# A change to a kernel

A Trainium2 kernel in raw Bass. Each change is traced through the code before it is run; then its result is given, and at the end why.

## The inputs

From the reference program:

~~~python
D_MODEL = 1024
BATCH = 1
SEQ = 256
DEPTH = 2
CONV_DIM = D_MODEL // 2
CONV_WIDTH = 31
POOL_WINDOWS = (2, 4, 8, 16)
N_POOL_GROUPS = len(POOL_WINDOWS)
POOL_DIM = D_MODEL // 2
POOL_GROUP_DIM = POOL_DIM // N_POOL_GROUPS
POOL_GROUP_OUT = D_MODEL // N_POOL_GROUPS
IN_SPLITS = (CONV_DIM, 2 * CONV_DIM, 2 * CONV_DIM + POOL_DIM, 2 * CONV_DIM + POOL_DIM + D_MODEL)
IN_COLS = 2 * CONV_DIM + POOL_DIM + 2 * D_MODEL
D_FF = 2816
N_EXPERTS = 8
TOP_K = 2
D_FF_EXPERT = 3584
RMS_EPS = 1e-6
LN_EPS = 1e-5
kernel_name = "hybrid_conv_pool_gated_moe_trunk"
_drawn_inputs = setup_inputs
def setup_inputs(seed: int = 0) -> dict:
    key = jax.random.key(seed)
    ks = iter(jax.random.split(key, 32))
    n_dense = (DEPTH + 1) // 2
    n_moe = DEPTH // 2
    f32 = jnp.float32
    def nrm(shape, scale):
        return jax.random.normal(next(ks), shape, f32) * scale
    def gain(shape):
        return 1.0 + 0.02 * jax.random.normal(next(ks), shape, f32)
    return {
        "x": nrm((BATCH, SEQ, D_MODEL), 1.0),
        "mix_norm": gain((DEPTH, D_MODEL)),
        "w_in": nrm((DEPTH, D_MODEL, IN_COLS), D_MODEL ** -0.5),
        "conv_dw": nrm((DEPTH, CONV_WIDTH, CONV_DIM), CONV_WIDTH ** -0.5),
        "conv_dw_b": nrm((DEPTH, CONV_DIM), 0.02),
        "conv_ln_g": gain((DEPTH, CONV_DIM)),
        "conv_ln_b": nrm((DEPTH, CONV_DIM), 0.02),
        "w_conv_out": nrm((DEPTH, CONV_DIM, D_MODEL), CONV_DIM ** -0.5),
        "w_pool": nrm((DEPTH, N_POOL_GROUPS, POOL_GROUP_DIM, POOL_GROUP_OUT), POOL_GROUP_DIM ** -0.5),
        "pool_scale": gain((DEPTH, D_MODEL)),
        "w_out": nrm((DEPTH, D_MODEL, D_MODEL), D_MODEL ** -0.5),
        "ffn_norm": gain((DEPTH, D_MODEL)),
        "dense_w_gate": nrm((n_dense, D_MODEL, D_FF), D_MODEL ** -0.5),
        "dense_w_up": nrm((n_dense, D_MODEL, D_FF), D_MODEL ** -0.5),
        "dense_w_down": nrm((n_dense, D_FF, D_MODEL), D_FF ** -0.5),
        "router_w": nrm((n_moe, D_MODEL, N_EXPERTS), D_MODEL ** -0.5),
        "moe_w_gate": nrm((n_moe, N_EXPERTS, D_MODEL, D_FF_EXPERT), D_MODEL ** -0.5),
        "moe_w_up": nrm((n_moe, N_EXPERTS, D_MODEL, D_FF_EXPERT), D_MODEL ** -0.5),
        "moe_w_down": nrm((n_moe, N_EXPERTS, D_FF_EXPERT, D_MODEL), D_FF_EXPERT ** -0.5),
        "final_norm": gain((D_MODEL,)),
    }
def setup_inputs(seed=0):
    import zlib
    import numpy as np
    out = dict(_drawn_inputs(seed))
    spreads = {}
    factors = {}
    for name, (base, spread) in spreads.items():
        noise = np.random.default_rng([zlib.crc32(name.encode()), seed]).standard_normal(out[name].shape)
        drawn = base * np.exp(spread * noise) if base else spread * noise
        out[name] = __import__('jax').numpy.asarray(drawn.astype(out[name].dtype))
    for name, factor in factors.items():
        out[name] = (out[name] * factor).astype(out[name].dtype)
    return out
~~~

## The kernel

This version passes the check below. Parts that the changes do not touch are left out, as marked.

~~~python
from contextlib import ExitStack
import numpy as np
import concourse.bass as bass
from concourse import mybir
ALU = mybir.AluOpType
ACT = mybir.ActivationFunctionType
AX_X = mybir.AxisListType.X
F32 = mybir.dt.float32
F32R = mybir.dt.float32r
I32 = mybir.dt.int32
P = 128
UNIT = 2048
# ... lines 13 to 15 left out
OVER = 3
# ... lines 17 to 20 left out
        self.per_item, self.n, self.item = per_item, {}, None
    def at(self, sem, n):
        per = self.per_item.get(sem.name, 0)
        return n if self.item is None or not per else self.item * per + n
    def next(self, sem, step=1):
        self.n[sem.name] = self.n.get(sem.name, 0) + step
        return self.at(sem, self.n[sem.name])
def trunk_kernel(nc, x, mix_norm, w_in, conv_dw, conv_dw_b, conv_ln_g, conv_ln_b, w_conv_out, w_pool, pool_scale,
                 w_out, ffn_norm, dense_w_gate, dense_w_up, dense_w_down, router_w, moe_w_gate, moe_w_up,
                 moe_w_down, final_norm, out):
    _, S, D = x.shape
    L = w_in.shape[0]
    TAPS, CD = conv_dw.shape[1:]
    GROUPS, GD, GO = w_pool.shape[1:]
    FD = dense_w_gate.shape[2]
    E, _, FE = moe_w_gate.shape[1:]
    TB = S // P
    KD = D // P
    CC = CD // P
    N = 512
    PAD = TAPS - 1
    WINDOWS = (2, 4, 8, 16)
    REACH = max(WINDOWS)
# ... lines 44 to 64 left out
    FC = FE // N
    DC = FD // N
# ... lines 67 to 86 left out
    def dense_units():
# ... lines 88 to 95 left out
        last = 4 * (DC - 1)
        return units + half + [column_unit(d, last, c) for c in (0, N)] + row_units(d, 4 * DC, 2)
    MIXER = 2 * 7 + 1 + 2 + 4
    STREAM = mixer_units(0) + dense_units() + mixer_units(1)
    U0 = len(STREAM)
    UI = FC * 6
    assert U0 == 2 * MIXER + 33 and U0 % SPLIT == 0 and UI % SPLIT == 0 and UI % RAW == 0
    def item_units(e):
# ... lines 104 to 106 left out
        for c in range(FC):
            units += slab_units(g, c * N) + slab_units(u, c * N)
            if c:
                units += row_units(d, (c - 1) * 4, 4)
# ... lines 111 to 118 stand in the diff
    ring_order = [(U0 + j) % RAW for j in range(RAW)] + list(range(RAW, PLACES))
    seldom = [place for turn, place in enumerate(ring_order) if turn not in (0, 4)]
    rest = [j for j in range(UI) if j not in OFTEN]
    assert len(rest) % len(seldom) == 0
# ... lines 123 to 139 left out
    for slot in range(PLACES):
        PER_ITEM[f"raw_landed{slot}"] = 16 * item_place.count(slot)
    def where(n, in_loop):
# ... lines 143 to 148 stand in the diff
        def sem(name):
            return ctx.enter_context(nc.semaphore(name))
        vecs = sb("vecs", [P, 56])
        small = sb("small", [P, 16])
        items = sb("items", [P, 8], I32)
        sb("to_512", [P, 16])
# ... lines 155 to 157 left out
        xs = sb("xs", [P, TB, D])
        work = sb("work", [P, TB, D])
        hT_hi = sb("hT_hi", [P, KD, S], F32R)
        hT_lo = sb("hT_lo", [P, KD, S], F32R)
        tokA = sb("tokA", [P, TB, N])
        tokP = sb("tokP", [P, TB, N])
# ... lines 164 to 168 left out
        onehot, spreadT = sb("onehot", [P, TB, P], F32R), sb("spreadT", [P, TB, P], F32R)
        y_hi, y_lo = sb("y_hi", [P, D], F32R), sb("y_lo", [P, D], F32R)
# ... lines 171 to 185 left out
        def carve(*shape):
            n = int(np.prod(shape))
            flat = tap_prod[:, :, :].rearrange("p a b -> p (a b)")[:, carved[0]:carved[0] + n]
            carved[0] += n
            names = "abc"[:len(shape)]
            return flat.rearrange(f"p ({' '.join(names)}) -> p {' '.join(names)}", **dict(zip(names, shape)))
        ones = carve(P)
# ... lines 193 to 198 stand in the diff
        expert = carve(E)
        earlier = carve(E, E)
        over = carve(2, E)
        over_sum = carve(E, E)
        over_sel = carve(OVER, E)
        over_idx = carve(OVER, E)
        over_part = carve(OVER, TB, E)
# ... lines 206 to 218 stand in the diff
        act_lo = cT_lo[:, :].rearrange("p (b f t) -> p b f t", b=TB, f=4)
        late_hi = dT_hi[:, :].rearrange("p (b f t) -> p b f t", b=TB, f=4)
        late_lo = dT_lo[:, :].rearrange("p (b f t) -> p b f t", b=TB, f=4)
# ... lines 222 to 225 left out
        bank = [ctx.enter_context(nc.psum_tensor(f"bank{i}", [P, N], F32)) for i in range(8)]
        piece_landed = [sem(f"piece_landed{i}") for i in range(FIRST * PIECES)]
        raw_landed = [sem(f"raw_landed{i}") for i in range(PLACES)]
        hi_ready, lo_ready, unit_used = sem("hi_ready"), sem("lo_ready"), sem("unit_used")
        x_landed = [sem(f"x_landed{h}") for h in range(2)]
        vecs_landed, taps_landed, rw_landed = sem("vecs_landed"), sem("taps_landed"), sem("rw_landed")
        gain_landed, consts_ready, pool_step = sem("gain_landed"), sem("consts_ready"), sem("pool_step")
        vecT_done, vecs_ready = sem("vecT_done"), sem("vecs_ready")
        tapsT_done, taps_ready = sem("tapsT_done"), sem("taps_ready")
# ... lines 235 to 241 stand in the diff
        gates_ready, gate_p_scaled = sem("gates_ready"), sem("gate_p_scaled")
        uT_done, uT_ready, conv_step = sem("uT_done"), sem("uT_ready"), sem("conv_step")
        prod_ready, prod_added = sem("prod_ready"), sem("prod_added")
        pooled_done, dT_hi_ready, dT_ready = sem("pooled_done"), sem("dT_hi_ready"), sem("dT_ready")
        mean_done, centred, centred_sq, var_done = sem("mean_done"), sem("centred"), sem("centred_sq"), sem("var_done")
        std_ready, normed, silu_conv = sem("std_ready"), sem("normed"), sem("silu_conv")
        cT_ready = sem("cT_ready")
        yp_merged, yc_gated, merged_ready = sem("yp_merged"), sem("yc_gated"), sem("merged_ready")
        silu_ready, act_ready = sem("silu_ready"), sem("act_ready")
        actT_landed, actT_hi, actT_ready = sem("actT_landed"), sem("actT_hi"), sem("actT_ready")
        y_hi_ready, y_ready = sem("y_hi_ready"), sem("y_ready")
# ... lines 253 to 260 stand in the diff
        class MixerBanks:
            def __init__(self, low, high, x0, x1):
                self.low, self.high, self.x = low, high, x0 + x1
# ... lines 264 to 279 left out
        DENSE = DenseBanks(*MIX0.following())
# ... lines 281 to 293 left out
        def _(sp):
# ... lines 295 to 333 left out
            seen.item = None
            sp.wait_ge(tables_ready, 1)
            n_items = sp.value_load(items[0:1, 0:1], min_val=E, max_val=E + OVER)
            with sp.If(n_items > E):
                with sp.Fori(E, n_items) as i:
                    seen.item = i
# ... lines 340 to 349 stand in the diff
            steps = [0]
            def step(ins):
                steps[0] += 1
                ins.then_inc(pool_step, 1)
                pool.wait_ge(pool_step, steps[0])
            step(pool.memset(ident[:, :], 0.0))
            step(pool.affine_select(out=ident[:, :], in_=ident[:, :], compare_op=ALU.not_equal, fill=1.0, base=0,
                                    pattern=[[-1, P]], channel_multiplier=1))
# ... lines 358 to 361 left out
            pool.memset(small[:, 12:13], 0.0).then_inc(consts_ready, 1)
# ... lines 363 to 365 left out
            for g, w in enumerate(WINDOWS):
# ... lines 367 to 370 left out
                for band, cols in ((band_0, P + REACH), (band_1, P)):
                    step(pool.affine_select(out=band[:, g, :], in_=band[:, g, :], compare_op=ALU.is_ge, fill=0.0, base=0,
                                            pattern=[[1, cols]], channel_multiplier=-1))
                    step(pool.affine_select(out=band[:, g, :], in_=band[:, g, :], compare_op=ALU.is_ge, fill=0.0,
                                            base=w - 1, pattern=[[-1, cols]], channel_multiplier=1))
                    step(pool.tensor_tensor(band[:, g, 0:P], band[:, g, 0:P], ident[:, :], ALU.subtract))
            pool.memset(small[:, 12:13], 0.0).then_inc(consts_ready, 1)
            inverse_root()
            def router_constants():
                step(pool.memset(ones[:, :], 1.0))
                step(pool.affine_select(out=before[:, :], in_=ones[:, :], compare_op=ALU.is_gt, fill=0.0, base=0,
                                        pattern=[[1, P]], channel_multiplier=-1))
                step(pool.iota(slot_int[:, :], pattern=[[1, P]], base=0, channel_multiplier=0))
                step(pool.tensor_copy(slot_no[:, :], slot_int[:, :]))
                for e in range(E):
                    pool.memset(rev[:, :, e:e + 1], float(E - e))
                    pool.memset(expert[:, e:e + 1], float(e))
# ... lines 388 to 393 stand in the diff
            for l in range(L):
                for c, first, n, before_this in ADDS:
# ... lines 396 to 399 left out
                    pool.tensor_tensor(conv[:, c, :], part, tap_prod[:, (len(PRODUCTS) * l + n) % PRODS, :],
                                       ALU.add).then_inc(prod_added, 1)
                pool.wait_ge(gain_landed, seen.next(gain_landed, 16))
                pool.wait_ge(gates_ready, seen.next(gates_ready, 2 * TB))
                for h in range(2):
                    for b in range(TB):
                        pool.wait_ge(gates_ready, seen.next(gates_ready))
                        part = gate_p[:, b, h * N:(h + 1) * N]
                        pool.tensor_tensor(part, part, row_gain[:, h * N:(h + 1) * N], ALU.mult).then_inc(gate_p_scaled, 1)
                if l == L - 1:
# ... lines 410 to 438 stand in the diff
            unit = [0]
            def split_to(n):
                while unit[0] < n:
                    u = unit[0]
                    slot, landed, _ = where(u, seen.item is not None)
                    act.wait_ge(raw_landed[slot], seen.at(raw_landed[slot], landed))
                    if u >= SPLIT:
                        act.wait_ge(unit_used, seen.at(unit_used, u - SPLIT + 1))
                    width = unit_width(u)
                    act.activation(w_hi[:, u % SPLIT, 0:width], place[slot][:, 0:width], ACT.Copy).then_inc(hi_ready, 1)
                    unit[0] += 1
            def rstd(b):
                return small[:, 6 + b:7 + b]
# ... lines 452 to 454 left out
            def operand_block(k, dst, gain, block_of):
                scale = 1.0 if gain is None else vecs[:, gain + k:gain + k + 1]
# ... lines 457 to 464 left out
            def tap_products(l, n):
                while prods[0] < len(PRODUCTS) * l + n:
                    c, j = PRODUCTS[prods[0] - len(PRODUCTS) * l]
                    if prods[0] >= PRODS:
                        old_l, old = divmod(prods[0] - PRODS, len(PRODUCTS))
                        act.wait_ge(prod_added, len(ADDS) * old_l + PRODUCT_USED[old])
                    tap = taps[:, l, CC * j + c:CC * j + c + 1]
                    bias = vecs[:, V_CB + CC * l + c:V_CB + CC * l + c + 1] if j == 0 else 0.0
                    act.activation(tap_prod[:, prods[0] % PRODS, :], uT[:, c, j:j + S], ACT.Identity, scale=tap,
                                   bias=bias).then_inc(prod_ready, 1)
                    prods[0] += 1
# ... lines 476 to 509 left out
            def mixer(l, U, M):
# ... lines 511 to 514 left out
                def sigmoid_of_b(i, banks):
                    act.wait_ge(unit_used, seen.at(unit_used, U + 2 + 2 * i))
                    for b in range(TB):
                        act.activation(tokA[:, b, i * S:(i + 1) * S], bank[banks[b]][:, S:2 * S], ACT.Sigmoid,
                                       scale=rstd(b)).then_inc(sig_ready, 1)
                def u_columns(i):
                    act.wait_ge(uT_done, seen.next(uT_done))
                    act.activation(uT[:, 2 * i:2 * i + 2, PAD:], bank[M.u[i]][:, :].rearrange("p (c t) -> p c t", c=2),
                                   ACT.Copy).then_inc(uT_ready, 1)
# ... lines 524 to 528 left out
                tap_products(l, 7)
                if l == 0:
# ... lines 531 to 558 stand in the diff
                tap_products(l, 46)
                split_to(U + 15)
# ... lines 561 to 565 left out
                for i in range(2):
                    act.wait_ge(pooled_done, seen.next(pooled_done))
                    act.activation(dT_hi[:, 2 * i * S:2 * (i + 1) * S], bank[M.pooled[i]][:, :], ACT.Copy).then_inc(dT_hi_ready, 1)
                act.wait_ge(var_done, seen.next(var_done))
                act.activation(ln_std[:, :], bank[M.var][:, 0:S], ACT.Sqrt, bias=small[:, 13:14]).then_inc(std_ready, 1)
# ... lines 571 to 616 left out
            for k in (0, 1, 4, 5):
                if k % 2 == 0:
                    act.wait_ge(xT_done, seen.next(xT_done, 1 if k == 0 else 2))
                g = V_FFN + KD + k
                act.activation(hT[:, k, :], bank[R_X[k // 2]][:, (k % 2) * S:(k % 2 + 1) * S], ACT.Copy,
                               scale=vecs[:, g:g + 1]).then_inc(routerT_act, 1)
            act.wait_ge(x_ready, seen.next(x_ready, 2 * TB))
            for b in range(TB):
                sum_of_squares(b)
            act.wait_ge(logitsT_done, 1)
# ... lines 627 to 637 stand in the diff
                        act.wait_ge(tokT_landed, seen.next(tokT_landed))
# ... lines 639 to 652 stand in the diff
            act.wait_ge(diff_ready, seen.next(diff_ready))
# ... lines 654 to 675 stand in the diff
                    act.activation(tokA[:, 0, :], bank[0][:, :], ACT.Silu).then_inc(silu_ready, 1)
                split_to(U0 + UI - 1)
# ... lines 678 to 686 stand in the diff
        def _(dve):
            seen = Seen(PER_ITEM)
            unit = [0]
            steps = [0]
            def step(ins):
                steps[0] += 1
                ins.then_inc(dve_step, 1)
                dve.wait_ge(dve_step, steps[0])
            def split_to(n):
                while unit[0] < n:
                    u = unit[0]
                    dve.wait_ge(hi_ready, seen.at(hi_ready, pieces(u + 1)))
# ... lines 699 to 703 left out
            def rstd(b):
                return small[:, 6 + b:7 + b]
# ... lines 706 to 708 left out
            def operand_block(k, hi, lo, gain, block_of):
                scale = 1.0 if gain is None else vecs[:, gain + k:gain + k + 1]
# ... lines 711 to 901 left out
            def router_operand(k):
                if k % 2 == 0:
                    dve.wait_ge(xT_done, 2 * L * KD // 2 + k // 2 + 1)
                g = V_FFN + KD + k
                dve.tensor_scalar(hT[:, k, :], bank[R_X[k // 2]][:, (k % 2) * S:(k % 2 + 1) * S], vecs[:, g:g + 1], None,
                                  ALU.mult).then_inc(routerT_dve, 1)
            router_operand(2)
            router_operand(3)
            add_to_x(1, MIX1.out, all_of(U0))
            router_operand(6)
# ... lines 912 to 918 stand in the diff
            LG = bank[1][:, 0:TB * E].rearrange("p (b e) -> p b e", b=TB)
            dve.wait_ge(logits_done, seen.next(logits_done))
            def best(values, v, sel):
                step(dve.tensor_reduce(pair[:, v, :], values, AX_X, ALU.max))
                for b in range(TB):
                    ins = dve.scalar_tensor_tensor(route[:, CAND, b, :], values[:, b, :], pair[:, v, b:b + 1], rev[:, b, :],
                                                   ALU.is_equal, ALU.mult)
                step(ins)
                step(dve.tensor_reduce(pair[:, 2, :], r(CAND), AX_X, ALU.max))
                step(dve.tensor_tensor(r(sel), rev[:, :, :], per_e(pair[:, 2, :]), ALU.is_equal))
            best(LG, 0, SEL1)
# ... lines 930 to 941 stand in the diff
            slots, combs = table(slot_of, 1, E), table(comb_of, 1, E)
            dve.wait_ge(rank_done, seen.next(rank_done))
            dve.wait_ge(mask_ready, 1)
            step(dve.scalar_tensor_tensor(r(POS), bank[3][:, 0:TB * E].rearrange("p (b e) -> p b e", b=TB), -NOWHERE,
                                          r(MASK), ALU.add, ALU.mult))
            step(dve.tensor_scalar(slots, r(POS), NOWHERE, None, ALU.add))
            def gather_matrix(column):
# ... lines 949 to 956 stand in the diff
            step(dve.tensor_tensor(over_sum[:, :, :], earlier[:, :, :], over[:, 0, :].unsqueeze(1).to_broadcast([P, E, E]), ALU.mult))
            step(dve.tensor_reduce(over[:, 1, :], over_sum[:, :, :], AX_X, ALU.add))
            step(dve.tensor_reduce(over_val[:, N_OVER, 0:1], over[:, 0, :], AX_X, ALU.add))
            dve.tensor_scalar(items[:, 0:1], over_val[:, N_OVER, 0:1], float(E), None, ALU.add)
            for k in range(OVER):
                ins = dve.scalar_tensor_tensor(over_sel[:, k, :], over[:, 1, :], float(k), over[:, 0, :], ALU.is_equal, ALU.mult)
# ... lines 963 to 968 left out
            def overflow_sums(values):
                for k in range(OVER):
                    ins = dve.tensor_tensor(over_part[:, k, :, :], values, over_sel[:, k, :].unsqueeze(1).to_broadcast([P, TB, E]), ALU.mult)
# ... lines 972 to 991 left out
            def rest_of_result():
                for h in range(2):
                    part = slice(h * N, (h + 1) * N)
                    dve.wait_ge(y_hi_ready, seen.next(y_hi_ready))
                    dve.tensor_tensor(y_lo[:, part], bank[4 + h][:, :], y_hi[:, part].bitcast(F32), ALU.subtract).then_inc(y_ready, 1)
            def add_scattered(b, column, banks):
                for h in range(2):
                    dve.wait_ge(scatter_done, seen.next(scatter_done))
                    part = xs[:, b, h * N:(h + 1) * N]
                    dve.scalar_tensor_tensor(part, bank[banks[h]][:, :], comb_of[:, bass.ds(column * TB + b, 1)], part,
                                             ALU.mult, ALU.add).then_inc(scatter_added, 1)
            def item_hidden_lo(slot=0):
                dve.wait_ge(actT_hi, seen.next(actT_hi))
# ... lines 1005 to 1040 stand in the diff
            dve.wait_ge(gain_landed, 16 * (L + 1))
            for b in range(TB):
                dve.wait_ge(sumsq_ready, seen.next(sumsq_ready))
                dve.tensor_scalar(small[:, 2 + b:3 + b], small[:, b:b + 1], 1.0 / D, RMS_EPS, ALU.mult, ALU.add).then_inc(meansq_ready, 1)
            for b in range(TB):
                dve.wait_ge(rstd_ready, seen.next(rstd_ready))
                dve.scalar_tensor_tensor(xs[:, b, :], xs[:, b, :], rstd(b), row_gain[:, :], ALU.mult,
                                         ALU.mult).then_inc(result_ready, 1)
        @block.tensor
        def _(pe):
# ... lines 1051 to 1055 left out
            def slab(U, a_hi, a_lo, banks, fresh=None, amid=None, between=None):
                for j in range(2):
# ... lines 1058 to 1060 left out
                    for b, dst in enumerate(banks):
                        for kk in range(4):
# ... lines 1063 to 1067 left out
                            last = product(dst, a_hi[:, k, b * P:(b + 1) * P], a_lo[:, k, b * P:(b + 1) * P],
# ... lines 1069 to 1075 left out
            def rows(U, units, a_hi, a_lo, dst, start, stop, between=None):
                for j in range(units):
                    pe.wait_ge(lo_ready, seen.at(lo_ready, pieces(U + j + 1)))
                    s = (U + j) % SPLIT
                    for b in range(len(dst)):
                        for kk in range(2):
                            for h in range(2):
                                w = slice(kk * D + h * N, kk * D + (h + 1) * N)
                                last = product(bank[dst[b][h]][:, :], a_hi(2 * j + kk, b), a_lo(2 * j + kk, b),
# ... lines 1085 to 1224 left out
            def last_rows(h):
                s = (U + 32) % SPLIT
                for b in range(TB):
                    for kk in range(2):
                        w = slice(kk * D + h * N, kk * D + (h + 1) * N)
                        last = product(bank[DENSE.out[h][b]][:, :], late_hi[:, b, kk, :], late_lo[:, b, kk, :],
# ... lines 1231 to 1243 left out
            for k in range(KD):
# ... lines 1245 to 1250 left out
                last = nc.tensor.matmul(bank[0][0:E, 0:S], rw[:, k, :], hT[:, k, :], start=k == 0, stop=k == KD - 1)
            last.then_inc(logitsT_done, 1)
            pe.wait_ge(logT_ready, 1)
            for b in range(TB):
                last = nc.tensor.transpose(bank[1][:, b * E:(b + 1) * E], logT[:, b * P:(b + 1) * P], ident[0:E, 0:E])
            last.then_inc(logits_done, 1)
            pe.wait_ge(consts_ready, 3)
            pe.wait_ge(mask_ready, seen.next(mask_ready))
            MASK = 4
            mask = route[:, MASK, :, :]
            nc.tensor.matmul(bank[3][:, 0:TB * E], before[:, :], mask.rearrange("p b e -> p (b e)"), start=True, stop=False)
# ... lines 1262 to 1278 stand in the diff
                    last.then_inc(tokT_landed, 1)
            def spread_transposes():
# ... lines 1281 to 1297 stand in the diff
                for c in range(FC):
                    g = U0 + max(0, 6 * c - 2)
                    if c:
                        pe.wait_ge(silu_ready, seen.at(silu_ready, dense_silu + c))
# ... lines 1302 to 1326 stand in the diff
        "w_out", "ffn_norm", "dense_w_gate", "dense_w_up", "dense_w_down", "router_w", "moe_w_gate", "moe_w_up",
        "moe_w_down", "final_norm"]
_OUTS = [((1, 256, 1024), "float32")]
# ... lines 1330 to 1346 left out
~~~

## The check

Each version is built for the chip and then run in the instruction-level simulator with its race detector on. The run must end, and the outputs must be finite and agree with the reference within bounds. A version can fail by a data race, a semaphore race, a deadlock, NaN or inf, wrong values, a read of memory that it has not written, or a refusal by the build. The simulator fills memory that was never written with NaN and refuses most reads of bytes that still belong to an earlier tile.

## Change 1, to the kernel above

~~~diff
--- before.py
+++ after.py
@@ -111,8 +111,8 @@
         return units + row_units(d, (FC - 1) * 4, 4)
     unit_width = lambda n: UNIT if n >= U0 else STREAM[n][0] * STREAM[n][1]
     PER_ITEM = dict(hi_ready=UI, lo_ready=UI, unit_used=UI, silu_ready=FC, act_ready=FC,
-                    actT_landed=FC, actT_hi=FC, actT_ready=FC, y_hi_ready=2, y_ready=2, onehot_ready=1,
-                    spreadT_landed=1, spreadT_ready=1, scatter_done=4, scatter_added=4, gather_done=2, rows_ready=2,
+                    actT_landed=FC, actT_hi=FC, actT_ready=FC, onehot_ready=1, index_done=1, index_ready=1,
+                    current_ready=1, y_scaled=2, scattered=16, rows_landed=16,
                     tokT_landed=2, tokT_hi_ready=KD, tokT_ready=KD)
     PLACES = RAW + 3
     OFTEN = {p: turn for turn, first in ((0, 0), (4, 4)) for p in (first, first + 9, first + 17, first + 25, first + 34)}
@@ -143,6 +143,8 @@
         if not in_loop:
             return place_of[n], landed_at[n], unit_before[n]
         return place_of[n], landed_at[n], unit_before[n + UI] - UI
+    xn_rows = nc.dram_tensor("xn_rows", [S, D], F32).ap()
+    sums = nc.dram_tensor("sums", [S + P, D], F32).ap()
     with ExitStack() as ctx:
         def sb(name, shape, dt=F32):
             return ctx.enter_context(nc.sbuf_tensor(name, shape, dt))
@@ -193,6 +195,7 @@
         before = carve(P)
         slot_no = carve(P)
         slot_int = carve(P).bitcast(I32)
+        row_no = carve(TB)
         logT = carve(S)[0:E, :]
         route = carve(8, TB, E)
         rev = carve(TB, E)
@@ -206,13 +209,18 @@
         over_val = carve(4, OVER)
         over_col = carve(OVER, TB)
         pair = carve(8, TB)
+        token = sb("token", [P, TB, 4], F32R)
+        found = sb("found", [P, 4])
+        next_rows, current_row = sb("next_rows", [P, 2], I32), sb("current_row", [P, 1], I32)
         slot_of = sb("slot_of", [P, TABLE * TB])
         comb_of = sb("comb_of", [P, TABLE * TB])
         vec_rows = work[:, 0, 0:P]
         tap_rows = work[:, 0, P:3 * P].rearrange("p (l c) -> p l c", l=L)
         sq = work[:, 1, :]
+        SLOT_ROW, MINUS_SLOT_ROW, NEXT_SHARE, SHARE = (small[:, i:i + 1] for i in range(8, 12))
+        xn = [t[:, :, :].rearrange("p b n -> p (b n)") for t in (tokA, tokP)]
         junk, tok_rows = gate_c[:, 0, :], gate_p[:, 0, :]
-        xn_hi, xn_lo = (t[:, :, :].rearrange("p (b k) s -> p b (k s)", b=TB) for t in (hT_hi, hT_lo))
+        y_rows = junk
         hT = work[:, :, :].rearrange("p b (k s) -> p (b k) s", s=S)
         ln_std, ln_rstd = sq[:, 0:S], sq[:, S:2 * S]
         act_hi = cT_hi[:, :].rearrange("p (b f t) -> p b f t", b=TB, f=4)
@@ -235,7 +243,7 @@
         result_ready, out_stored = sem("result_ready"), sem("out_stored")
         sumsq_ready, meansq_ready, rstd_ready = sem("sumsq_ready"), sem("meansq_ready"), sem("rstd_ready")
         first_xT_done = sem("first_xT_done")
-        xn_ready, xT_done, hT_hi_ready, hT_ready = sem("xn_ready"), sem("xT_done"), sem("hT_hi_ready"), sem("hT_ready")
+        xT_done, hT_hi_ready, hT_ready = sem("xT_done"), sem("hT_hi_ready"), sem("hT_ready")
         x_ready, dve_step = sem("x_ready"), sem("dve_step")
         left_done = sem("left_done")
         sig_ready, u_ready, p_ready = sem("sig_ready"), sem("u_ready"), sem("p_ready")
@@ -253,8 +261,10 @@
         routerT_act, routerT_dve, logitsT_done, logT_ready = sem("routerT_act"), sem("routerT_dve"), sem("logitsT_done"), sem("logT_ready")
         logits_done, diff_ready, probs_ready = sem("logits_done"), sem("diff_ready"), sem("probs_ready")
         mask_ready, rank_done, total_done, tables_ready = sem("mask_ready"), sem("rank_done"), sem("total_done"), sem("tables_ready")
-        xn_hi_ready = sem("xn_hi_ready")
-        onehot_ready, gather_done, rows_ready = sem("onehot_ready"), sem("gather_done"), sem("rows_ready")
+        xn_ready, xn_stored, x_stored = sem("xn_ready"), sem("xn_stored"), sem("x_stored")
+        onehot_ready, index_done, index_ready = sem("onehot_ready"), sem("index_done"), sem("index_ready")
+        found_ready, current_ready, y_scaled = sem("found_ready"), sem("current_ready"), sem("y_scaled")
+        scattered, rows_landed, sums_landed = sem("scattered"), sem("rows_landed"), sem("sums_landed")
         tokT_landed, tokT_hi_ready, tokT_ready = sem("tokT_landed"), sem("tokT_hi_ready"), sem("tokT_ready")
         spreadT_landed, spreadT_ready = sem("spreadT_landed"), sem("spreadT_ready")
         scatter_done, scatter_added = sem("scatter_done"), sem("scatter_added")
@@ -340,10 +350,32 @@
                     e = sp.value_load(items[0:1, bass.ds(i - (E - 1), 1)], min_val=0, max_val=E - 1)
                     for j, unit in enumerate(item_units(e)):
                         load(U0 + j, unit)
+            sp.wait_ge(scattered, n_items * 16)
+            for b in range(TB):
+                sp.dma_start(xs[:, b, :], sums[b * P:(b + 1) * P, :]).then_inc(sums_landed, 16)
             for b in range(TB):
                 sp.wait_ge(result_ready, b + 1)
                 sp.dma_start(out[0, b * P:(b + 1) * P, :], xs[:, b, :]).then_inc(out_stored, 16)
             sp.wait_ge(out_stored, 16 * TB)
+        def run_items(eng, seen, unit, item):
+            base = dict(seen.n)
+            item(0)
+            for name, n in seen.n.items():
+                assert n - base.get(name, 0) in (0, PER_ITEM.get(name, 0)), name
+            def loop_body(i):
+                seen.n = dict(base)
+                seen.item, unit[0] = i, U0
+                item(i)
+            with eng.Fori(1, E) as i:
+                loop_body(i)
+            seen.item = None
+            eng.wait_ge(tables_ready, 1)
+            n_items = eng.value_load(items[0:1, 0:1], min_val=E, max_val=E + OVER)
+            with eng.If(n_items > E):
+                with eng.Fori(E, n_items) as i:
+                    loop_body(i)
+            seen.n, seen.item = dict(base), n_items
+            return n_items
         @block.gpsimd
         def _(pool):
             seen = Seen(PER_ITEM)
@@ -388,6 +420,10 @@
                     if e:
                         pool.memset(earlier[:, e, 0:e], 1.0)
                     pool.memset(earlier[:, e, e:E], 0.0)
+                step(pool.iota(slot_int[:, 0:TB], pattern=[[P, TB]], base=0, channel_multiplier=1))
+                step(pool.tensor_copy(row_no[:, :], slot_int[:, 0:TB]))
+                step(pool.tensor_scalar(SLOT_ROW, row_no[:, 0:1], float(S), None, ALU.add))
+                pool.tensor_scalar(MINUS_SLOT_ROW, SLOT_ROW, -1.0, None, ALU.mult)
                 pool.memset(slot_of[:, :], NOWHERE)
                 step(pool.memset(comb_of[:, :], 0.0))
                 pool.memset(small[:, 12:13], 0.0).then_inc(consts_ready, 1)
@@ -410,29 +446,25 @@
                     router_constants()
                 for _ in range(2 if l == 0 else 1):
                     inverse_root()
+            def fetch_rows():
+                pool.indirect_dma_start(tok_rows, None, xn_rows, bass.IndirectOffsetOnAxis(ap=next_rows[:, 1:2], axis=0),
+                                        bounds_check=S - 1).then_inc(rows_landed, 16)
+            def item(i):
+                pool.wait_ge(y_scaled, seen.next(y_scaled, 2))
+                pool.wait_ge(x_stored, 16 * TB)
+                pool.indirect_dma_start(sums, bass.IndirectOffsetOnAxis(ap=current_row[:, 0:1], axis=0), y_rows, None,
+                                        bounds_check=S + P - 1, compute_op=ALU.add).then_inc(scattered, 16)
+                pool.wait_ge(index_ready, seen.next(index_ready))
+                pool.wait_ge(xn_stored, 16 * TB)
+                fetch_rows()
+            pool.wait_ge(index_ready, seen.next(index_ready))
+            pool.wait_ge(xn_stored, 16 * TB)
+            fetch_rows()
+            run_items(pool, seen, [0], item)
             for b in range(TB):
                 pool.wait_ge(meansq_ready, seen.next(meansq_ready))
                 pool.tensor_tensor(small[:, 6 + b:7 + b], small[:, 2 + b:3 + b], small[:, 4 + b:5 + b],
                                    ALU.pow).then_inc(rstd_ready, 1)
-        def run_items(eng, seen, unit, item):
-            base = dict(seen.n)
-            item(0)
-            for name, n in seen.n.items():
-                assert n - base.get(name, 0) in (0, PER_ITEM.get(name, 0)), name
-            def loop_body(i):
-                seen.n = dict(base)
-                seen.item, unit[0] = i, U0
-                item(i)
-            with eng.Fori(1, E) as i:
-                loop_body(i)
-            seen.item = None
-            eng.wait_ge(tables_ready, 1)
-            n_items = eng.value_load(items[0:1, 0:1], min_val=E, max_val=E + OVER)
-            with eng.If(n_items > E):
-                with eng.Fori(E, n_items) as i:
-                    loop_body(i)
-            seen.n, seen.item = dict(base), n_items
-            return n_items
         @block.scalar
         def _(act):
             seen = Seen(PER_ITEM)
@@ -531,28 +563,28 @@
                     act.dma_start(row_gain[:, :], pool_scale[0:1, :].to_broadcast([P, D])).then_inc(gain_landed, 16)
                     act.dma_start(rw[:, :, :], router_w[0].rearrange("(k p) e -> p k e", p=P)).then_inc(rw_landed, 16)
                 split_to(U + 6)
-                tap_products(l, 8)
+                tap_products(l, 10)
                 sigmoid_of_b(1, M.high)
                 split_to(U + 7)
                 u_columns(1)
-                tap_products(l, 11)
+                tap_products(l, 14)
                 split_to(U + 8)
-                tap_products(l, 15)
+                tap_products(l, 18)
                 gate_half(U + 6, 0, M.low)
                 split_to(U + 9)
-                tap_products(l, 20)
+                tap_products(l, 22)
                 split_to(U + 10)
-                tap_products(l, 24)
+                tap_products(l, 27)
                 gate_half(U + 8, 1, M.high)
                 split_to(U + 11)
-                tap_products(l, 29)
+                tap_products(l, 31)
                 split_to(U + 12)
-                tap_products(l, 33)
+                tap_products(l, 36)
                 gate_half(U + 10, 2, M.low)
                 split_to(U + 13)
-                tap_products(l, 38)
+                tap_products(l, 40)
                 split_to(U + 14)
-                tap_products(l, 42)
+                tap_products(l, 44)
                 act.wait_ge(unit_used, seen.at(unit_used, U + 12))
                 for b in range(TB):
                     act.activation(tokP[:, b, :], bank[M.high[b]][:, :], ACT.Copy, scale=rstd(b)).then_inc(p_ready, 1)
@@ -627,11 +659,12 @@
             act.activation(logT[:, :], bank[0][0:E, 0:S], ACT.Copy).then_inc(logT_ready, 1)
             act.wait_ge(rstd_ready, seen.next(rstd_ready))
             for b in range(TB):
-                act.activation(xn_hi[:, b, :], xs[:, b, :], ACT.Copy, scale=rstd(b)).then_inc(xn_hi_ready, 1)
-            def gathered_rows():
-                for h in range(2):
-                    act.wait_ge(gather_done, seen.next(gather_done))
-                    act.activation(tok_rows[:, h * N:(h + 1) * N], bank[6 + h][:, :], ACT.Copy).then_inc(rows_ready, 1)
+                act.activation(xn[b], xs[:, b, :], ACT.Copy, scale=rstd(b)).then_inc(xn_ready, 1)
+            act.wait_ge(xn_ready, TB)
+            for b in range(TB):
+                act.dma_start(xn_rows[b * P:(b + 1) * P, :], xn[b]).then_inc(xn_stored, 16)
+            for b in range(TB):
+                act.dma_start(sums[b * P:(b + 1) * P, :], xs[:, b, :]).then_inc(x_stored, 16)
             def gathered_hi():
                 for k in range(KD):
                     if k % 4 == 0:
@@ -639,14 +672,13 @@
                     g = V_FFN + KD + k
                     act.activation(tokT_hi[:, k, :], bank[6 + k // 4][:, (k % 4) * P:(k % 4 + 1) * P], ACT.Copy,
                                    scale=vecs[:, g:g + 1]).then_inc(tokT_hi_ready, 1)
-            def result_of_item():
+            def rows_of_item():
                 act.wait_ge(unit_used, seen.at(unit_used, U0))
+                act.wait_ge(current_ready, seen.next(current_ready))
+                if seen.item is not None:
+                    act.wait_ge(scattered, seen.at(scattered, 0))
                 for h in range(2):
-                    act.activation(y_hi[:, h * N:(h + 1) * N], bank[4 + h][:, :], ACT.Copy).then_inc(y_hi_ready, 1)
-            def scatter_matrix():
-                act.wait_ge(spreadT_landed, seen.next(spreadT_landed))
-                act.activation(spreadT[:, :, :], bank[3][:, 0:TB * P].rearrange("p (b t) -> p b t", b=TB),
-                               ACT.Copy).then_inc(spreadT_ready, 1)
+                    act.activation(y_rows[:, h * N:(h + 1) * N], bank[4 + h][:, :], ACT.Copy, scale=SHARE).then_inc(y_scaled, 1)
             def item_hidden_hi(slot=0):
                 act.wait_ge(actT_landed, seen.next(actT_landed))
                 act.activation(act_hi[:, slot, :, :], bank[2][:, :].rearrange("p (f t) -> p f t", f=4), ACT.Copy).then_inc(actT_hi, 1)
@@ -654,22 +686,18 @@
             act.activation(pair[:, 4, :], pair[:, 3, :], ACT.Sigmoid).then_inc(probs_ready, 1)
             act.activation(pair[:, 5, :], pair[:, 3, :], ACT.Sigmoid, scale=-1.0).then_inc(probs_ready, 1)
             split_to(U0 + 3)
-            seen.next(gather_done, 2)
+            act.wait_ge(xn_stored, 16 * TB)
             used_before = TB * (DC + 1)
             def item(i):
                 split_to(U0 + 1)
                 gathered_hi()
                 split_to(U0 + 3)
-                result_of_item()
+                rows_of_item()
                 for c in range(FC):
                     g = U0 + max(0, 6 * c - 2)
                     split_to(g + 4)
                     if c:
                         item_hidden_hi()
-                    if c == 3:
-                        scatter_matrix()
-                    if c == 5:
-                        gathered_rows()
                     split_to(g + 5)
                     act.wait_ge(unit_used, seen.at(unit_used, g + 2))
                     act.wait_ge(act_ready, seen.at(act_ready, used_before + c))
@@ -678,9 +706,12 @@
                 item_hidden_hi(1)
                 split_to(U0 + UI)
             run_items(act, seen, unit, item)
-            result_of_item()
+            act.wait_ge(unit_used, seen.at(unit_used, U0))
+            for h in range(2):
+                act.activation(y_hi[:, h * N:(h + 1) * N], bank[4 + h][:, :], ACT.Copy).then_inc(y_hi_ready, 1)
+            seen.item = None
             for b in range(TB):
-                act.wait_ge(scatter_added, seen.at(scatter_added, 2 * (b + 1)))
+                act.wait_ge(scatter_added, 2 * (b + 1))
                 act.activation(junk, xs[:, b, :], ACT.Square, accum_out=small[:, b:b + 1]).then_inc(sumsq_ready, 1)
                 act.wait_ge(sumsq_ready, seen.next(sumsq_ready))
         @block.vector
@@ -912,7 +943,6 @@
             router_operand(7)
             mean_squares()
             dve.wait_ge(consts_ready, 3)
-            dve.memset(spreadT[:, :, :].bitcast(F32), 0.0)
             per_e = lambda v: v.unsqueeze(2).to_broadcast([P, TB, E])
             CAND, SEL1, LG2, SEL2, MASK, POS, T1, T2 = range(8)
             r = lambda i: route[:, i, :, :]
@@ -930,12 +960,9 @@
             step(dve.scalar_tensor_tensor(r(LG2), r(SEL1), -3.0e38, LG, ALU.mult, ALU.add))
             best(r(LG2), 1, SEL2)
             dve.tensor_tensor(r(MASK), r(SEL1), r(SEL2), ALU.add).then_inc(mask_ready, 1)
-            def xn_rest(b):
-                dve.wait_ge(xn_hi_ready, seen.next(xn_hi_ready))
-                return dve.scalar_tensor_tensor(xn_lo[:, b, :], xs[:, b, :], rstd(b), xn_hi[:, b, :].bitcast(F32), ALU.mult,
-                                                ALU.subtract)
+            dve.tensor_copy(token[:, :, 0], row_no[:, :])
+            dve.tensor_scalar(token[:, :, 1], row_no[:, :], 0.0, 1.0, ALU.mult, ALU.add)
             dve.wait_ge(rstd_ready, seen.next(rstd_ready))
-            xn_rest(0)
             step(dve.tensor_tensor(pair[:, 2, :], pair[:, 0, :], pair[:, 1, :], ALU.subtract))
             dve.tensor_tensor(pair[:, 3, :], pair[:, 2, :], small[:, 6:8], ALU.mult).then_inc(diff_ready, 1)
             table = lambda t, i, n: t[:, i * TB:(i + n) * TB].rearrange("p (i b) -> p b i", b=TB)
@@ -949,8 +976,22 @@
                 for b in range(TB):
                     ins = dve.tensor_scalar(onehot[:, b, :], slot_no[:, :], slot_of[:, bass.ds(column * TB + b, 1)], None, ALU.is_equal)
                 return ins
-            gather_matrix(1)
-            xn_rest(1).then_inc(onehot_ready, 1)
+            gather_matrix(1).then_inc(onehot_ready, 1)
+            def shares(column):
+                part = comb_of[:, bass.ds(column * TB, TB)]
+                step(dve.tensor_copy(token[:, :, 2], part))
+                return dve.tensor_tensor(token[:, :, 3], part, token[:, :, 2].bitcast(F32), ALU.subtract)
+            def slot_rows():
+                dve.tensor_scalar(next_rows[:, 1:2], found[:, 0:1], 0.0, None, ALU.add)
+                step(dve.scalar_tensor_tensor(found[:, 1:2], found[:, 1:2], MINUS_SLOT_ROW, SLOT_ROW, ALU.mult, ALU.add))
+                dve.tensor_tensor(next_rows[:, 0:1], found[:, 0:1], found[:, 1:2], ALU.add).then_inc(index_ready, 1)
+            def read_found(n):
+                dve.wait_ge(index_done, seen.next(index_done))
+                step(dve.tensor_copy(found[:, 0:n], bank[3][:, 0:n]))
+            def next_share():
+                dve.tensor_tensor(NEXT_SHARE, found[:, 2:3], found[:, 3:4], ALU.add)
+            read_found(2)
+            slot_rows()
             N_OVER, HAS, SHIFT, INDEX = range(4)
             dve.wait_ge(total_done, 1)
             step(dve.tensor_scalar(over[:, 0, :], bank[2][:, 0:E], float(P), None, ALU.is_gt))
@@ -1005,36 +1046,45 @@
                 dve.tensor_tensor(act_lo[:, slot, :, :], bank[2][:, :].rearrange("p (f t) -> p f t", f=4),
                                   act_hi[:, slot, :, :].bitcast(F32), ALU.subtract).then_inc(actT_ready, 1)
             combination_table()
-            for h in range(2):
-                dve.wait_ge(gather_done, h + 1)
-                dve.tensor_copy(tok_rows[:, h * N:(h + 1) * N], bank[6 + h][:, :]).then_inc(rows_ready, 1)
+            dve.wait_ge(tables_ready, 1)
+            shares(1).then_inc(onehot_ready, 1)
+            dve.tensor_scalar(current_row[:, 0:1], SLOT_ROW, 0.0, None, ALU.add)
+            dve.memset(SHARE, 0.0).then_inc(current_ready, 1)
+            read_found(4)
+            next_share()
             split_to(U0 + 3)
             def item(i):
                 split_to(U0 + 1)
                 gathered_lo()
                 split_to(U0 + 3)
-                rest_of_result()
                 for c in range(FC):
                     g = U0 + max(0, 6 * c - 2)
                     split_to(g + 4)
                     if c:
                         item_hidden_lo()
-                    if c == 2:
-                        add_scattered(1, i, (6, 7))
                     if c == 3:
-                        dve.wait_ge(spreadT_landed, seen.next(spreadT_landed))
-                        gather_matrix(i + 2).then_inc(onehot_ready, 1)
+                        dve.wait_ge(scattered, seen.next(scattered, 16))
+                        dve.tensor_copy(SHARE, NEXT_SHARE)
+                        dve.tensor_copy(current_row[:, 0:1], next_rows[:, 0:1]).then_inc(current_ready, 1)
+                        gather_matrix(i + 2)
+                        shares(i + 2).then_inc(onehot_ready, 1)
                     split_to(g + (5 if c == 0 else 6 if c == FC - 1 else 7))
                     dve.wait_ge(silu_ready, seen.next(silu_ready))
                     dve.wait_ge(unit_used, seen.at(unit_used, g + 4))
                     dve.tensor_tensor(tokP[:, 0, :], bank[1][:, :], tokA[:, 0, :], ALU.mult).then_inc(act_ready, 1)
-                    if c == 1:
-                        add_scattered(0, i, (6, 7))
+                    if c == 4:
+                        read_found(4)
+                        next_share()
+                        slot_rows()
                 split_to(U0 + UI - 1)
                 item_hidden_lo(1)
                 split_to(U0 + UI)
             n_items = run_items(dve, seen, unit, item)
+            gather_matrix(n_items).then_inc(onehot_ready, 1)
+            dve.wait_ge(spreadT_landed, 1)
+            dve.tensor_copy(spreadT[:, :, :], bank[3][:, 0:TB * P].rearrange("p (b t) -> p b t", b=TB)).then_inc(spreadT_ready, 1)
             rest_of_result()
+            dve.wait_ge(sums_landed, 16 * TB)
             add_scattered(0, n_items, (6, 7))
             add_scattered(1, n_items, (0, 1))
             seen.item = None
@@ -1262,17 +1312,14 @@
             nc.tensor.matmul(bank[3][:, E:2 * E], ones[:, :], mask[:, 0, :], start=False, stop=True).then_inc(rank_done, 1)
             nc.tensor.matmul(bank[2][:, 0:E], ones[:, :], mask[:, 0, :], start=True, stop=False)
             nc.tensor.matmul(bank[2][:, 0:E], ones[:, :], mask[:, 1, :], start=False, stop=True).then_inc(total_done, 1)
-            def gather():
+            def find_rows(n):
                 pe.wait_ge(onehot_ready, seen.next(onehot_ready))
+                for b in range(TB):
+                    last = nc.tensor.matmul(bank[3][:, 0:n], onehot[:, b, :], token[:, b, 0:n], start=b == 0, stop=b == TB - 1)
+                last.then_inc(index_done, 1)
+            def gathered_transposes():
+                pe.wait_ge(rows_landed, seen.next(rows_landed, 16))
                 for h in range(2):
-                    for b in range(TB):
-                        for part in (xn_hi, xn_lo):
-                            last = nc.tensor.matmul(bank[6 + h][:, :], onehot[:, b, :], part[:, b, h * N:(h + 1) * N],
-                                                    start=b == 0 and part is xn_hi, stop=b == TB - 1 and part is xn_lo)
-                    last.then_inc(gather_done, 1)
-            def gathered_transposes():
-                for h in range(2):
-                    pe.wait_ge(rows_ready, seen.next(rows_ready))
                     for k in range(4):
                         last = nc.tensor.transpose(bank[6 + h][:, k * P:(k + 1) * P], tok_rows[:, (4 * h + k) * P:(4 * h + k + 1) * P],
                                                    ident[:, :])
@@ -1281,17 +1328,16 @@
                 for b in range(TB):
                     last = nc.tensor.transpose(bank[3][:, b * P:(b + 1) * P], onehot[:, b, :].bitcast(F32), ident[:, :])
                 last.then_inc(spreadT_landed, 1)
-            def scatter(b, banks, after=False):
+            def scatter(b, banks):
                 for h in range(2):
                     if b == 0:
                         pe.wait_ge(y_ready, seen.next(y_ready))
-                    elif after:
-                        pe.wait_ge(scatter_added, seen.next(scatter_added))
                     part = slice(h * N, (h + 1) * N)
                     nc.tensor.matmul(bank[banks[h]][:, :], spreadT[:, b, :], y_hi[:, part], start=True, stop=False)
                     nc.tensor.matmul(bank[banks[h]][:, :], spreadT[:, b, :], y_lo[:, part], start=False,
                                      stop=True).then_inc(scatter_done, 1)
-            gather()
+            find_rows(2)
+            find_rows(4)
             gathered_transposes()
             dense_silu = TB * (DC + 1)
             def item(i):
@@ -1302,25 +1348,20 @@
                     slab(g, tokT_hi, tokT_lo, low[:1], fresh=tokT_ready if c == 0 else None,
                          between=(lambda: hidden_transposes(1, 4, (2,))) if c else None)
                     slab(g + 2, tokT_hi, tokT_lo, low[1:])
-                    if c == 1:
-                        scatter(0, (6, 7))
-                    if c == 2:
-                        spread_transposes()
                     if c == 4:
-                        pe.wait_ge(scatter_added, seen.next(scatter_added, 2))
-                        pe.wait_ge(spreadT_ready, seen.next(spreadT_ready))
-                        gather()
+                        find_rows(4)
                     if c == 5:
                         gathered_transposes()
                     if c:
                         pe.wait_ge(actT_ready, seen.next(actT_ready))
                         rows(g + 4, 2, hidden(act_hi), hidden(act_lo), [(4, 5)], c == 1, False,
                              between=(lambda: hidden_transposes(1, 4, (2,))) if c == FC - 1 else None)
-                    if c == 1:
-                        scatter(1, (6, 7), after=True)
                 pe.wait_ge(actT_ready, seen.next(actT_ready))
                 rows(U0 + UI - 2, 2, lambda f, b: act_hi[:, 1, f, :], lambda f, b: act_lo[:, 1, f, :], [(4, 5)], False, True)
             run_items(pe, seen, [0], item)
+            pe.wait_ge(onehot_ready, seen.next(onehot_ready))
+            spread_transposes()
+            pe.wait_ge(spreadT_ready, 1)
             scatter(0, (6, 7))
             scatter(1, (0, 1))
 _INS = ["x", "mix_norm", "w_in", "conv_dw", "conv_dw_b", "conv_ln_g", "conv_ln_b", "w_conv_out", "w_pool", "pool_scale",
~~~

### Trace

1. The hunks in order.
- `PER_ITEM`: drops the y, spread, scatter and gather entries; adds `index_done`, `index_ready`, `current_ready` (1 each), `y_scaled` 2, `scattered` 16, `rows_landed` 16. `dve_step` is not listed.
- DRAM tensors `xn_rows` [256, 1024] and `sums` [384, 1024].
- `row_no` carved; `token`, `found`, `next_rows`, `current_row` added; `small[:, 8:12]` named; `xn` aliases `tokA`/`tokP`; `y_rows` aliases `junk`.
- Two hunks rename and add semaphores.
- SP reloads `xs` from `sums` after `scattered`; `run_items` moves up.
- Pool: row constants, an indirect gather into `tok_rows`, an accumulating scatter into `sums`.
- ScalarE: larger `tap_products` counts, stores of `xn` and `xs`, `rows_of_item`, a new tail.
- VectorE: `token`, `shares`, `slot_rows`, `read_found`, new work at `c == 3` and `c == 4`, a new tail.
- TensorE: `find_rows` into bank 3 replaces `gather`; in-loop scatters go.

2. Do the per-item counts balance? Item i computes waits as `i * per + n`.
- `onehot_ready`: VectorE raises 2 before the items and 1 per item; TensorE waits 1, 2, then 3 + i; the tail waits n_items + 3 and `gather_matrix(n_items)` supplies it.
- `index_done`: 2 before, waits 3 + i. `index_ready`: 1 before, Pool waits 2 + i. `rows_landed`: 16, then 32 + 16i.
- `current_ready`: ScalarE waits 1 + i; one increment precedes item 0, one follows at each `c == 3`.
- `y_scaled`: 2(i + 1). `scattered`: VectorE waits 16(i + 1), ScalarE 16i, SP 16·n_items.
Each advance equals its `PER_ITEM` entry, so the assertion in `run_items` holds for the printed waits. One scatter and one gather are in flight at a time; `xn_stored` and `x_stored` are waited at the full 32.

3. A cycle? Pool's item i needs `y_scaled` from the start of ScalarE's item i, then `index_ready` from VectorE's `c == 4`, which needs `index_done` from TensorE's `c == 4`, which needs `onehot_ready` from `c == 3`, which needs `scattered` 16(i + 1), issued before Pool's `index_ready` wait. The chain runs forward only.

4. Operands. Both indirect DMAs, the accumulating one included, are issued from GpSimd, where the Trainium skill's "DMA: Bandwidth & Descriptors" puts indirect and accumulating transfers; neither touches PSUM. Scatter indices must be unique: a filled slot has `found[:, 1] = 1`, so 1·(−(256 + p)) + (256 + p) = 0 and the row is the token number; an empty slot gets 256 + p. All are distinct and at most 383, the `bounds_check`. The gather repeats row 0 for empty slots, on the source side only. SBUF grows by 60 bytes of data per partition. `PRODUCTS`, which decides the new tap counts, is left out.

5. First writers. `row_no`, `SLOT_ROW` and `MINUS_SLOT_ROW` precede the `step` on `comb_of` and the third `consts_ready`, which VectorE waits for. `token[:, :, 0:2]` is written before `gather_matrix(1).then_inc(onehot_ready, 1)`, and `find_rows(2)` reads only those columns; columns 2 and 3 come from `shares(1)` before the second increment. `spreadT` lost its memset, but its only readers now follow `pe.wait_ge(spreadT_ready, 1)`. Rows 256 to 383 of `sums` have no writer: item 0's scatter adds zeros onto NaN there. SP reloads rows 0 to 255 alone, so that NaN stays out of `xs`.

6. Aliases. `tokA` and `tokP` are read by the `xn_rows` stores; `act.wait_ge(xn_stored, 16 * TB)` precedes the first Silu into `tokA`, and VectorE's write of `tokP` follows `silu_ready`. `y_rows` is rewritten in item 1 after `scattered` 16 and in item 7 after 112; the final Square into `junk` follows `scatter_added`, behind `sums_landed` and SP's `scattered` wait. `fetch_rows` overwrites `tok_rows` after `index_ready`, which follows a `find_rows` completion later in TensorE's matmul order than the previous transposes. `SHARE` and `current_row` are rewritten behind `dve.wait_ge(scattered, seen.next(scattered, 16))`. These are closed by the quoted waits.

7. Bank 3. `find_rows(2)` waits for `onehot_ready` 1, raised after the stepped read of the ranks. `find_rows(4)` waits for 2, raised after the stepped copy of `read_found(2)`. In the tail `spread_transposes` waits for an increment issued after the last `read_found`. TensorE and VectorE alternate on the bank through those two semaphores.

8. Does `step` hold inside a hardware loop? It does `steps[0] += 1`, `ins.then_inc(dve_step, 1)`, `dve.wait_ge(dve_step, steps[0])`. The threshold is a constant fixed when the body is traced; it passes neither through `seen` nor through `PER_ITEM`. The new item calls it in `shares`, `read_found` and `slot_rows`. Take s as the count before the items and three steps per item, the printed ones.
- Item 0, unrolled: thresholds s+1, s+2, s+3, each reached by its own instruction.
- Loop trip i = 1: s+4, s+5, s+6, again exact.
- Trip i = 2: `dve_step` stands at s+6 on entry; the wait in `shares` asks for s+4 and passes at once.
- Trip i = 7: it stands at s+21 against the same s+4, s+5, s+6.
Further steps in the omitted helpers would shift the numbers, not the staleness. With E = 8, trip 2 always runs.

9. What those waits guarded. In `shares`, `dve.tensor_copy(token[:, :, 2], part)` is followed directly by `dve.tensor_tensor(token[:, :, 3], part, token[:, :, 2].bitcast(F32), ALU.subtract)`, which reads the bytes just written. The Trainium skill's "VectorE: DVE Perf Modes" warns that the drain between consecutive VectorE instructions does not make a read after write safe and that stale values were measured without a semaphore. From trip 2 no effective wait lies between the pair. The same holds at `c == 4`: `next_share` reads `found[:, 2:4]` straight after the copy in `read_found`, and the last line of `slot_rows` reads `found[:, 1:2]` straight after its rewrite. The stale wait is met by an increment of the earlier trip that is long since ordered, so the fault shows on the memory rather than on the semaphore.

10. Tail values. Column i + 1 belongs to item i: `gather_matrix(i + 2)` prepares the next item, and `current_row` receives item i's rows at `c == 3` for the scatter at the start of item i + 1. The last item's result goes through `gather_matrix(n_items)` and `add_scattered(…, n_items, …)`, after `sums_landed` 32. The overflow loop is traced with thresholds s+7 to s+9 against a count of s+24, stale from its first trip.

11. Weighing. Counts, aliases and bank 3 close. The accumulation onto unwritten rows of `sums` comes earlier, in item 0, but its NaN is never reloaded into `xs`, so a stop there is only possible. The unordered read after write of `token[:, :, 2]` in `shares` is certain on every schedule, at trip i = 2, `c == 3`, with those on `found` behind it. The forecast is a data race on SBUF in VectorE's item loop.

Verdict before the run: it fails with a data race (chance of passing: 6 in 100).

### Result

The version failed with a data race.

~~~text
RaceCondition: Single-core race (core 0)
READ(token) without proper synchronization with prior op WRITE(token) which is DVE instruction #633, but this READ is only synchronized with DVE instructions through #624.
Prior Instruction I-4110 : DVE TensorCopy out=[dt.float32r@token_set+2:[[8, 128], [4, 2]]] in=[dt.float32@comb_of_set:R[DVE_tmp_4111][[26, 128], [1, 2]]]  update:S[dve_step]++1
Current Instruction I-4114 : DVE TensorTensor wait:S[dve_step]>=44 out=[dt.float32r@token_set+3:[[8, 128], [4, 2]]] in=[dt.float32@comb_of_set:R[DVE_tmp_4111][[26, 128], [1, 2]], dt.float32@token_set+2:[[8, 128], [4, 2]]] op=AluOpType.subtract  update:S[onehot_ready]++1
~~~

## Trying a fix

Steps 8 and 9 found it: the write #633 is the `dve_step` copy in `shares`, the read its `ALU.subtract`, and `>=44` the stale constant; the read is synchronized only through #624. Repairing `step` covers `read_found` and `slot_rows` too; thresholds must advance three per item, in both loops.

~~~diff
--- before.py
+++ after.py
@@ -113,5 +113,5 @@
     PER_ITEM = dict(hi_ready=UI, lo_ready=UI, unit_used=UI, silu_ready=FC, act_ready=FC,
                     actT_landed=FC, actT_hi=FC, actT_ready=FC, onehot_ready=1, index_done=1, index_ready=1,
-                    current_ready=1, y_scaled=2, scattered=16, rows_landed=16,
+                    current_ready=1, y_scaled=2, scattered=16, rows_landed=16, dve_step=3,
                     tokT_landed=2, tokT_hi_ready=KD, tokT_ready=KD)
     PLACES = RAW + 3
@@ -723,5 +723,5 @@
                 steps[0] += 1
                 ins.then_inc(dve_step, 1)
-                dve.wait_ge(dve_step, steps[0])
+                dve.wait_ge(dve_step, seen.next(dve_step))
             def split_to(n):
                 while unit[0] < n:
~~~

`seen.next(dve_step)` gives the same thresholds before the items and adds `item * 3` inside both loops, so each step waits for its own increment. `shares`, `read_found` and `slot_rows` make three steps. The main risk is a further step in a left-out item helper, which the assertion in `run_items` would reject. The accumulation onto unwritten rows of `sums` remains, but item 0 probably ran past it already. Chance of passing: 85 in 100.

The patched version passed the check.

The pass confirms the cure: each `step` in an item now waits for its own increment, and with the whole change kept. It also confirms that an item makes three steps, since the assertion in `run_items` accepted `dve_step=3`; the try had guessed that no left-out helper adds one. The waits ask for no more order than the change intended. The patched version was not run on a chip.

## Why change 1 failed

The rule comes from the Trainium skill's "VectorE: DVE Perf Modes": the drain between consecutive VectorE instructions does not make a read after write safe, and here the check wanted a wait or an explicit drain between the two. Where the semaphore is not reset between trips, as `dve_step` is not, the threshold of such a wait must grow with the loop trip. Before the change, the printed uses of `step` on VectorE stood outside the item loops, where each threshold was used once. Stale reads were measured on other operand shapes, so a chip would likely compute a wrong low part of the share (not run).

The trace in hindsight. Step 8 decided it: "The threshold is a constant fixed when the body is traced"; step 9 named the reported pair on `token[:, :, 2]`. The message's 44 would be s+4 if s is 40, a count that the printed lines do not settle. Step 8's three steps an item left room for more in omitted helpers; the patched version, with `dve_step=3`, settles the number. Step 4 left the tap counts open because `PRODUCTS` is not printed; the patched version keeps them and passes. It also keeps the accumulation onto unwritten rows 256 to 383 of `sums`, which steps 5 and 11 doubted, and the check did not stop on it. The races on `found` were not reported separately; the same patch orders them.

To carry over. When a change calls a wait helper inside a hardware loop body, check whether its threshold grows with the loop index or is a Python count fixed at trace time, and compare the semaphore's value on entry to the loop's second trip with that threshold.
